# A change to a kernel

A Trainium2 kernel in raw Bass. Each change is traced through the code before it is run; then its result is given, and at the end why.

## The inputs

From the reference program:

~~~python
D_MODEL = 1024
BATCH = 1
SEQ = 512
DEPTH = 2
DEC_BATCH = 8
DEC_SEQ = 8
PAST_LEN = 4096
PAGE_SIZE = 128
POOL_WIDTH = D_MODEL // 2
POOL_WINDOWS = (2, 4, 8, 16)
POOL_GROUPS = len(POOL_WINDOWS)
POOL_GROUP_DIM = POOL_WIDTH // POOL_GROUPS
POOL_BUF = max(POOL_WINDOWS) - 1
RET_WIDTH = D_MODEL - POOL_WIDTH
RET_HEADS = 4
RET_HEAD_DIM = RET_WIDTH // RET_HEADS
RET_CHUNK = 128
ROPE_BASE = 10000.0
IN_WIDTH = POOL_WIDTH + 4 * RET_WIDTH
N_EXPERT_GROUPS = 4
EXPERTS_PER_GROUP = 4
N_EXPERTS = N_EXPERT_GROUPS * EXPERTS_PER_GROUP
EXPERT_TOP_K = 2
D_EXPERT = D_MODEL // 4
RMS_EPS = 1e-6
GN_EPS = 1e-5
kernel_name = "hybrid_pool_retention_hmoe_step"
_drawn_inputs = setup_inputs
def setup_inputs(seed: int = 0) -> dict:
    key = jax.random.key(seed)
    ks = jax.random.split(key, 20)
    f32 = jnp.float32
    nrm = lambda k, s, sc: jax.random.normal(k, s, f32) * sc
    return {
        "x_prompt": nrm(ks[0], (BATCH, SEQ, D_MODEL), 1.0),
        "x_sample": nrm(ks[1], (DEC_BATCH, DEC_SEQ, D_MODEL), 1.0),
        "cache_pool": nrm(ks[2], (DEPTH, DEC_BATCH, POOL_BUF, POOL_WIDTH), 1.0),
        "state_ret": nrm(ks[3], (DEPTH, DEC_BATCH, RET_HEADS, RET_HEAD_DIM, RET_HEAD_DIM), 0.5),
        "norm_mix": 1.0 + nrm(ks[4], (DEPTH, D_MODEL), 0.02),
        "w_in": nrm(ks[5], (DEPTH, D_MODEL, IN_WIDTH), D_MODEL ** -0.5),
        "w_pool": nrm(ks[6], (DEPTH, POOL_GROUPS, POOL_GROUP_DIM, POOL_GROUP_DIM), POOL_GROUP_DIM ** -0.5),
        "pool_scale": 1.0 + nrm(ks[7], (DEPTH, POOL_WIDTH), 0.1),
        "ret_gn": 1.0 + nrm(ks[8], (DEPTH, RET_WIDTH), 0.02),
        "w_out": nrm(ks[9], (DEPTH, D_MODEL, D_MODEL), D_MODEL ** -0.5),
        "norm_ffn": 1.0 + nrm(ks[10], (DEPTH, D_MODEL), 0.02),
        "w_router_group": nrm(ks[11], (DEPTH, D_MODEL, N_EXPERT_GROUPS), D_MODEL ** -0.5),
        "b_router_group": nrm(ks[12], (DEPTH, N_EXPERT_GROUPS), 0.01),
        "w_router_expert": nrm(ks[13], (DEPTH, D_MODEL, N_EXPERTS), D_MODEL ** -0.5),
        "b_router_expert": nrm(ks[14], (DEPTH, N_EXPERTS), 0.01),
        "w_gate": nrm(ks[15], (DEPTH, N_EXPERTS, D_MODEL, D_EXPERT), D_MODEL ** -0.5),
        "w_up": nrm(ks[16], (DEPTH, N_EXPERTS, D_MODEL, D_EXPERT), D_MODEL ** -0.5),
        "w_down": nrm(ks[17], (DEPTH, N_EXPERTS, D_EXPERT, D_MODEL), D_EXPERT ** -0.5),
        "norm_final": 1.0 + nrm(ks[18], (D_MODEL,), 0.02),
    }
def setup_inputs(seed=0):
    import zlib
    import numpy as np
    out = dict(_drawn_inputs(seed))
    spreads = {}
    factors = {'ret_gn': 3.214, 'b_router_group': 2.782, 'b_router_expert': 11.819, 'norm_final': 8.385}
    for name, (base, spread) in spreads.items():
        noise = np.random.default_rng([zlib.crc32(name.encode()), seed]).standard_normal(out[name].shape)
        drawn = base * np.exp(spread * noise) if base else spread * noise
        out[name] = __import__('jax').numpy.asarray(drawn.astype(out[name].dtype))
    for name, factor in factors.items():
        out[name] = (out[name] * factor).astype(out[name].dtype)
    return out
~~~

## The kernel

This version passes the check below. Parts that the changes do not touch are left out, as marked.

~~~python
from contextlib import ExitStack
import numpy as np
import concourse.bass as bass
from concourse import mybir
ALU = mybir.AluOpType
ACT = mybir.ActivationFunctionType
AX = mybir.AxisListType
F32 = mybir.dt.float32
F32R = mybir.dt.float32r
BF16 = mybir.dt.bfloat16
I32 = mybir.dt.int32
U32 = mybir.dt.uint32
P = 128
D = 1024
SEQ, DECB, DECS, PAST = 512, 8, 8, 4096
NL = 2
KC = D // P
NT = 5
LAST = NT - 1
NSAMP = DECB * DECS
# ... lines 21 to 24 left out
BUF = 15
# ... lines 26 to 49 left out
def constant_tables():
# ... lines 51 to 55 left out
    pos[:, LAST] = PAST + p % DECS
# ... lines 57 to 71 left out
    def kdecay_sample(first):
        late = np.where(np.arange(NH) >= first, f(DECS), f(0))[None]
        return np.exp(((DECS - 1.0 - (p % DECS)).astype(f)[:, None] - late) * log_g[None]) * scale
# ... lines 75 to 77 left out
    seq_mask = (p[:, None] // DECS == np.arange(DECB)[None]) & (p[:, None] < NSAMP)
    valid = np.ones((P, NT), f)
    valid[NSAMP:, LAST] = 0
    parts = {
        "ident": np.eye(P), "inv": np.broadcast_to(invc[None], (P, NH, 16)),
        "cos": np.cos(ang), "sin": np.sin(ang), "nsin": -np.sin(ang),
        "decay": np.stack([decay(P), decay(DECS)], 1),
        "cosT": np.concatenate([np.cos(ang)[:, :LAST]] * 2, 2).transpose(2, 1, 0),
        "sinT": np.concatenate([np.sin(ang)[:, :LAST], -np.sin(ang)[:, :LAST]], 2).transpose(2, 1, 0),
        "gneps": np.stack([row_eps(P), by_half(row_eps(DECS))], 1),
# ... lines 88 to 92 left out
        "quarters": p[:, None] % 32 == np.arange(20)[None],
# ... lines 94 to 106 left out
    chunk = np.exp(f(P) * log_g), np.exp(f(DECS) * log_g)
    return at, np.concatenate(cols, 1).astype(f), tri.astype(f), chunk
def build(nc, a, o):
# ... lines 110 to 114 left out
    with ctx:
# ... lines 116 to 121 left out
        def tile(name, shape, dt=F32, off=None):
            size = int(np.prod(shape[1:])) * (2 if dt == BF16 else 4)
            return nc.alloc_sbuf_tensor_at(name, shape, dt, offset=place(size) if off is None else off)
# ... lines 125 to 133 left out
        cpT = tile("cpT", [P, NH, DECB * BUF], off=gn_at + 2048)
        wr_padded = tile("wr", [P, KC * 20 + 12])
        wr = wr_padded[:, 0:KC * 20].rearrange("p (k n) -> p k n", k=KC)
# ... lines 137 to 144 left out
        wgu = [tile(f"wgu{s}", [P, KC, 2 * F], off=slot_at[s]) for s in range(3)]
        wdn = [tile(f"wdn{s}", [P, 2, D], off=slot_at[s] + 16 * 1024) for s in range(3)]
        gul = [tile(f"gul{s}", [P, KC, 2 * F], F32R, off=slot_at[s]) for s in range(3)]
        dnl = [tile(f"dnl{s}", [P, 2, D], F32R, off=slot_at[s] + 16 * 1024) for s in range(3)]
        z = tile("z", [P, NT, 4, PW], off=shared)
        x_in = tile("x_in", [P, KC, SEQ + NSAMP], off=shared)
        raw = [tile(f"raw{i}", [P, PW], off=shared + 40 * 1024 + 2048 * i) for i in range(RAW)]
        region = place(40 * 1024)
# ... lines 153 to 159 stand in the diff
        hgTh = tile("hgTh", [P, KC, P], F32R, off=region + 4096 * 6)
        hgTl = tile("hgTl", [P, KC, P], F32R, off=region + 4096 * 7)
        act = tile("act", [P, F], off=region + 4096 * 9)
        actTh = tile("actTh", [P, 2, P], F32R, off=region + 4096 * 9 + 1024)
        actTl = tile("actTl", [P, 2, P], F32R, off=region + 4096 * 9 + 2048)
        endTh = tile("endTh", [P, 2, P], F32R, off=region + 4096)
        endTl = tile("endTl", [P, 2, P], F32R, off=region + 4096 + 1024)
        pidx = tile("pidx", [P, NT * NE], U32, off=region + 4096 * 9 + 3072)
        tidx = tile("tidx", [P, NT * NE], U32, off=region + 4096 * 9 + 3072 + 320)
        tmpf = tile("tmpf", [P, NT * NE], off=region + 4096 * 9 + 3072 + 640)
        rowidx = tile("rowidx", [P, 2, NE], U32)
        tab = region + 4096 * 3
# ... lines 172 to 182 left out
        hgT = tile("hgT", [P, KC, P], off=region + 4096 * 6)
        actT = tile("actT", [P, 2, P], off=region + 4096 * 9 + 1024)
# ... lines 185 to 201 left out
        lg = route("lg", [P, NT, 20])
        gd = route("gd", [P, NT, 4])
        gds = route("gds", [P, NT, 4])
        brms = route("brms", [P, NT, 20])
# ... lines 206 to 210 left out
        both = route("both", [P, 2, NT, NE], BF16)
# ... lines 212 to 237 left out
        still = tile("still", [P, P], BF16)
        s0_at = [place(4096) for i in range(2)]
        s0 = [tile(f"s0{h}", [P, DECB, P], off=(s0_at + [region + 20 * 1024, region + 24 * 1024])[h]) for h in range(NH)]
        s0_end = [tile(f"s0_end{h}", [P, DECB, P], off=s0_at[h]) for h in range(LATE)]
        kv_end = tile("kv_end", [P, 2 * LATE, P], off=region + 32 * 1024)
        s_out = [s0[2], tile("s_out3", [P, DECB, P], off=region + 32 * 1024)]
# ... lines 244 to 263 left out
        gu3_at, dn3_at = (s0_at[0], d_at), (gn_at, region + 4096 * 8)
# ... lines 265 to 269 left out
        ps = [twin[i // 2][:, i % 2, :] for i in range(8)]
        xn_d = nc.dram_tensor("xn_d", (SEQ + NSAMP, D), F32).ap()
        y_d = nc.dram_tensor("y_d", (2 * TOK, D), F32).ap()
        kv_d = nc.dram_tensor("kv_d", (NSAMP, 2 * LATE, P), F32).ap()
        def sem(name):
            return ctx.enter_context(nc.semaphore(name))
        cst_ld = sem("cst_ld"); row_ld = [sem(f"row_ld{t}") for t in range(NT)]; gain_ld = sem("gain_ld"); gcol_ld = sem("gcol_ld")
        small_ld = sem("small_ld"); raw_ld = [sem(f"raw_ld{i}") for i in range(RAW)]
        s0_ld = [sem(f"s0_ld{h}") for h in range(NH)]; gu_ld = [[sem(f"gu_ld{s}_{h}") for h in range(2)] for s in range(3)]
        dn_ld = [[sem(f"dn_ld{s}_{k}") for k in range(2)] for s in range(3)]
        gu3_ld = [sem(f"gu3_ld{h}") for h in range(2)]; dn3_ld = [sem(f"dn3_ld{k}") for k in range(2)]
        gat = [sem(f"gat{i}") for i in range(3)]
# ... lines 282 to 289 stand in the diff
        xmm = sem("xmm"); xw = sem("xw"); xw_part = sem("xw_part"); z_part = sem("z_part"); z_sum = sem("z_sum"); sg_done = sem("sg_done")
        ut_done = sem("ut_done"); uT_done = sem("uT_done"); win_done = sem("win_done"); d_done = sem("d_done")
        yp_done = sem("yp_done"); phi = sem("phi"); plo = sem("plo")
        rope = sem("rope"); kd_done = sem("kd_done"); qk_tr = sem("qk_tr"); qk_ev = sem("qk_ev")
        sc_mm = sem("sc_mm"); sc_ev = sem("sc_ev"); o_mm = sem("o_mm"); kv_mm = sem("kv_mm");         st_ready = sem("st_ready"); gn_st = sem("gn_st"); gn_rt = sem("gn_rt")
        gn_free = sem("gn_free"); on_done = sem("on_done"); on_tr = sem("on_tr"); ohi = sem("ohi"); olo = sem("olo")
        vb_done = sem("vb_done"); skv_mm = sem("skv_mm"); s_new = sem("s_new"); s_late = sem("s_late"); qm_done = sem("qm_done"); lgq_mm = sem("lgq_mm"); lgq_out = sem("lgq_out")
        names_p = sem("names_p"); names_b = sem("names_b"); rstd_done = sem("rstd_done"); lg_mm = sem("lg_mm"); exp_out = sem("exp_out")
        xg_done = sem("xg_done")
        taken_done = sem("taken_done"); pos_mm = sem("pos_mm")
        tab_ready = sem("tab_ready"); tab_mm = sem("tab_mm"); tidx_done = sem("tidx_done"); most_done = sem("most_done")
        ghi = sem("ghi"); glo = sem("glo"); gpe = sem("gpe")
        dhi = sem("dhi"); dlo = sem("dlo"); dpe = sem("dpe")
        t_mm = sem("t_mm"); hg_hi = sem("hg_hi"); hg_lo = sem("hg_lo"); silu_done = sem("silu_done")
        act_done = sem("act_done"); at_mm = sem("at_mm"); at_hi = sem("at_hi"); at_lo = sem("at_lo")
        yA = sem("yA"); yV = sem("yV")
        comb = sem("comb"); gdiag_done = sem("gdiag_done"); sum_mm = sem("sum_mm")
        ov = [{k: sem(f"ov{L}_{k}") for k in ("ld", "g", "t", "h", "gu", "s", "a", "at", "aT", "d", "y", "sc")}
              for L in range(NL)]
        dve_chain = sem("dve_chain"); pool_chain = sem("pool_chain")
        def c(name, *shape):
            v = cst[:, at[name][0]:at[name][1]]
            if len(shape) == 1:
                return v.rearrange("p (a b) -> p a b", a=shape[0])
            if len(shape) == 2:
                return v.rearrange("p (a b c) -> p a b c", a=shape[0], b=shape[1])
            return v
# ... lines 317 to 326 left out
        def own_queries(h, half):
            return qm[:, h // 2, 2 * (h % 2) + half, :].rearrange("p (b s) -> p b s", s=40)[:, :, 0:DECS]
# ... lines 329 to 344 left out
        def tokens(t):
            return NSAMP if t == LAST else P
# ... lines 347 to 358 left out
        def ffn_hi_done(L):
            return 15 * L + KC
        def ffn_lo_done(L):
            return 15 * L + KC + 1
        def squares(i):
            return 16 * NL + i + 1
        def summed(t):
            return twin[BY_PE[t][0] // 2][0:tokens(t), :, :].rearrange("p a b -> p (a b)")
# ... lines 367 to 375 left out
        def x_there(eng, L, t):
            if L:
                eng.wait_ge(comb, COMBS * (L - 1) + (6, 7, 8, 10, 11)[t])
            else:
                eng.wait_ge(row_ld[t], 16)
                eng.wait_ge(ready0, 4)
# ... lines 382 to 462 left out
        def _(sp):
# ... lines 464 to 468 left out
            def load_gain(n):
                if n:
                    sp.wait_ge(xn_done, 5 * n)
# ... lines 472 to 497 left out
            def overflow(L):
# ... lines 499 to 501 left out
                with sp.If(n > P):
# ... lines 503 to 511 left out
                    for t in range(NT):
                        sp.dma_start(back[t][0:tokens(t), :], y_d[t * P:t * P + tokens(t), :]).then_inc(v["ld"], 16)
                with sp.Else():
                    sp.wait_ge(most_done, L + 1)
            def pool_tables(L):
                if L:
                    sp.wait_ge(comb, COMBS * L)
                sp.dma_start(cpT[:, :, :], a["pool_cols"][L]).then_inc(small_ld, 16)
                sp.dma_start(wpool[:, :, :], a["w_pool"][L]).then_inc(small_ld, 16)
                sp.dma_start(pscale[:, :], a["pool_scale"][L]).then_inc(small_ld, 16)
            def late_tables(L):
                there = small_ld if L else cst_ld
# ... lines 524 to 530 stand in the diff
                sp.wait_ge(dpe, 2 * (NE * L + NE - 2))
                for t in range(NT):
                    sp.dma_start(back[t][0:tokens(t), :], y_d[t * P:t * P + tokens(t), :]).then_inc(gu3_ld[0] if t == 1 else early_ld[min(t, 1)], 16)
            def late_rows(L, t):
                dst = back[LAST][NSAMP:P, :] if t == LAST and L + 1 == NL else term(t, 1)[0:tokens(t), :]
                sp.dma_start(dst, y_d[TOK + t * P:TOK + t * P + tokens(t), :]).then_inc(row_ld[t], 16)
            def store_states(L):
                for h in range(LATE):
                    sp.wait_ge(s_new, LATE * L + h + 1)
# ... lines 540 to 567 left out
            for L in range(NL):
                for s in range(RAW, WIN_STEPS):
# ... lines 570 to 579 left out
                    if s == 20:
                        for t in (3, LAST):
                            z_there(sp, L, 0, t)
                        sp.dma_start(o["new_pool_prompt"][L, 0], unat[P - BUF:P, 3, :]).then_inc(upool_st, 16)
                        sp.dma_start(o["new_pool_sample"][L, :, BUF - DECS:BUF, :], unat[0:NSAMP, LAST, :]).then_inc(upool_st, 16)
# ... lines 585 to 606 left out
                sp.wait_ge(lg_mm, 3 * (L + 1))
# ... lines 608 to 641 left out
                        load_raw(L + 1, s)
                overflow(L)
                for s in range(3):
                    sp.wait_ge(y_sc[s], 16 * EUSES[s] * (L + 1))
                for i, t in enumerate(FINAL if L + 1 == NL else range(NT)):
                    late_rows(L, t)
                    if i == 1 and L + 1 < NL:
                        for s in range(RAW, EARLY[L + 1]):
# ... lines 650 to 657 stand in the diff
        @block.gpsimd
        def _(pool):
            chain = [0]
            def link(ins):
                chain[0] += 1
                ins.then_inc(pool_chain, 1)
                pool.wait_ge(pool_chain, chain[0])
            pool.memset(eps[:, 0:1], EPS_RMS).then_inc(ready0, 1)
            pool.memset(eps[:, 1:2], EPS_GN).then_inc(ready0, 1)
            pool.memset(uT[:, :], 0.0).then_inc(ready0, 1)
            def rotate(L, t, qk):
# ... lines 669 to 675 left out
                last = pool.tensor_tensor(v, ropA[:, :, :, :], ropB[:, :, :, :], ALU.add)
# ... lines 677 to 681 left out
            def rotate_turned(L, h):
# ... lines 683 to 688 left out
                link(pool.tensor_tensor(v, turnA[:, :], turnB[:, :], ALU.add))
            def window(L, g):
# ... lines 691 to 694 left out
                for r in range(g + 1):
# ... lines 696 to 698 left out
                    pool.tensor_tensor(dst[:, lo:UW], src[:, lo:UW], src[:, lo - n:UW - n], ALU.add).then_inc(win_done, 1)
# ... lines 700 to 720 left out
            for L in range(NL):
# ... lines 722 to 748 left out
                for h in range(NH):
                    for half in range(2):
                        last = pool.tensor_copy(own_queries(h, half), qT[:, h, 32 * half:32 * half + 32].rearrange("p (b s) -> p b s", s=DECS))
# ... lines 752 to 763 left out
                for half in range(2):
                    cols = slice(512 * half, 512 * half + 512)
                    pool.wait_ge(xw, 15 * L + NT * (1 + half) + NT)
                    if half == 0:
                        pool.wait_ge(sq_done, 16 * L + 2 * NT)
                    else:
                        pool.wait_ge(sq_done, 16 * L + 3 * NT + 1)
                    pool.tensor_tensor(xn[1][LAST][0:NSAMP, cols], x[0:NSAMP, LAST, cols], gain[0:NSAMP, cols], ALU.mult).then_inc(xg_done, 1)
                pool.wait_ge(lg_mm, 3 * (L + 1))
# ... lines 773 to 816 left out
        def o_hi(eng, L, t):
            eng.wait_ge(on_tr, NT * L + t + 1)
            eng.activation(hT[:, NH:KC, hi_cols(t)], heads(ps[B_ON[t % 2]][:, :])[:, :, 0:tokens(t)], ACT.Copy).then_inc(ohi, 1)
        @block.scalar
        def _(sc):
# ... lines 822 to 824 left out
            def mix_square(L, t):
                x_there(sc, L, t)
                sc.activation(xn[0][t][:, :], x[:, t, :], ACT.Square, accum_out=ss[:, t:t + 1]).then_inc(sq_done, 1)
            def mix_root(L):
                sc.wait_ge(sq_done, 16 * L + NT)
                sc.activation(rms[:, :], ss[:, :], ACT.Sqrt, bias=eps[:, 0:1], scale=1.0 / D).then_inc(rms_done, 1)
            def mix_hi(L, t, halves=range(2)):
                for half in halves:
                    i = 2 * t + half
                    sc.wait_ge(tr_done, 20 * L - 10 + i + 1)
                    sc.activation(hT[:, 4 * half:4 * half + 4, hi_cols(t)],
                                  tr_bank(0, i).rearrange("p (k c) -> p k c", k=4)[:, :, 0:tokens(t)], ACT.Copy).then_inc(hi_done, 1)
            def ffn_square(L, t, half):
# ... lines 838 to 840 left out
                cols = slice(512 * half, 512 * half + 512)
                sc.activation(xn[1][t][:, cols], x[:, t, cols], ACT.Square, accum_out=(ss, ss2)[half][:, t:t + 1]).then_inc(sq_done, 1)
            def ffn_first_half(L):
                sc.wait_ge(sq_done, 16 * L + 2 * NT)
                sc.activation(ssb[:, :], ss[:, :], ACT.Identity, bias=eps[:, 0:1], scale=1.0 / D).then_inc(sq_done, 1)
            def ffn_root(L, t):
                sc.wait_ge(sq_done, 16 * L + 2 * NT + t + 2)
                sc.activation(rms[:, t:t + 1], ss2[:, t:t + 1], ACT.Sqrt, bias=ssb[:, t:t + 1], scale=1.0 / D).then_inc(rms_done, 1)
            def ffn_rows(L, t):
# ... lines 850 to 856 stand in the diff
                n = tokens(t)
                sc.dma_start(xn_d[t * P:t * P + n, :], xn[1][t][0:n, :]).then_inc(xn_st, 16)
            def scaled_rows(L):
                sc.wait_ge(xg_done, 2 * (L + 1))
                sc.wait_ge(rstd_done, 2 * L + 2)
                sc.activation(xn[1][LAST][0:NSAMP, :], xn[1][LAST][0:NSAMP, :], ACT.Copy, scale=rstd[0:NSAMP, LAST:NT]).then_inc(xn_done, 1)
            def late_state(L, h, n):
                sc.wait_ge(skv_mm, 6 * L + LATE_STEPS.index((h, n)) + 1)
# ... lines 865 to 875 left out
            def last_root(i):
                t = FINAL[i]
                n = tokens(t)
                if t in BY_PE:
                    sc.wait_ge(sum_mm, list(BY_PE).index(t) + 1)
                    sc.activation(xn[0][t][0:n, :], summed(t), ACT.Square, accum_out=ss[0:n, t:t + 1]).then_inc(sq_done, 1)
                else:
                    sc.wait_ge(comb, comb_at(t))
                    sc.activation(xn[0][t][:, :], x[:, t, :], ACT.Square, accum_out=ss[:, t:t + 1]).then_inc(sq_done, 1)
                sc.wait_ge(sq_done, squares(i))
                sc.activation(rms[0:n, t:t + 1], ss[0:n, t:t + 1], ACT.Sqrt, bias=eps[0:n, 0:1], scale=1.0 / D).then_inc(rms_done, 1)
# ... lines 887 to 925 left out
            def dn_hi(L, e, s, n, ks=range(2)):
                X = NE * L + e
                for k in ks:
# ... lines 929 to 936 left out
            def rows_hi(L, e, halves=range(2)):
                for half in halves:
                    ks = slice(4 * half, 4 * half + 4)
                    if first(e) and half == 0:
                        sc.wait_ge(t_mm, rows_turned(L, e, 0) - 1)
                        sc.activation(hgTh[:, 0:2, :], ps[3][:, 0:2 * P].rearrange("p (k c) -> p k c", k=2), ACT.Copy).then_inc(hg_hi, 1)
                        ks = slice(2, 4)
                    sc.wait_ge(t_mm, rows_turned(L, e, half))
                    sc.activation(hgTh[:, ks, :], ps[1 + half][:, :].rearrange("p (k c) -> p k c", k=4)[:, ks.start - 4 * half:, :],
# ... lines 946 to 986 left out
                sc.activation(samp[:, :, 1:16], cpT[:, g, :].rearrange("p (b s) -> p b s", b=DECB), ACT.Copy).then_inc(uT_done, 1)
                sc.wait_ge(ut_done, NH * L + g + 1)
                sc.activation(uT[:, 16:16 + SEQ], ps[6][:, :], ACT.Copy).then_inc(uT_done, 1)
                sc.activation(samp[:, :, 16:24], ps[7][:, 0:NSAMP].rearrange("p (b s) -> p b s", b=DECB), ACT.Copy).then_inc(uT_done, 1)
            def pool_hi(L, g):
                sc.wait_ge(small_ld, 96 * L + 64)
                sc.wait_ge(yp_done, NH * L + g + 1)
                sc.activation(hP[:, g, 0:SEQ], ps[6][:, :], ACT.Copy, scale=pscale[:, g:g + 1]).then_inc(phi, 1)
# ... lines 995 to 1001 stand in the diff
                if t == LAST:
                    sc.activation(qT[:, :, :], heads(ps[B_Q][:, :]), ACT.Copy).then_inc(qk_ev, 1)
                sc.activation(kT[:, :, :], heads(ps[B_K][:, :]), ACT.Copy).then_inc(qk_ev, 1)
            def key_decay(L, t):
                sc.wait_ge(rope, NT * L + t + 1)
                if t >= 2:
                    sc.wait_ge(kv_mm, LAST * L + t - 1)
                for h in range(NH):
# ... lines 1010 to 1016 left out
            def first_hi(k):
                raw_there(sc, 0, k)
                sc.activation(hT[:, k, 0:SEQ + NSAMP], x_in[:, k, :], ACT.Copy).then_inc(hi_done, 1)
            sc.dma_start(raw[0][:, :], a["w_in"][0, 0:P, 0:PW]).then_inc(raw_ld[0], 16)
            sc.wait_ge(ready0, 4)
            for L in range(NL):
                if L == 0:
# ... lines 1024 to 1026 left out
                    sc.wait_ge(hi_done, 1)
# ... lines 1028 to 1088 left out
                for t in range(LAST):
                    if t >= 2:
                        logits_out(L, t - 2)
                    ffn_square(L, t, 1)
                    ffn_root(L, t)
                    if t:
                        xn_out(L, t - 1)
                    ffn_rows(L, t)
                xn_out(L, 3)
# ... lines 1098 to 1103 stand in the diff
                table(ACT.Exp)
                sc.wait_ge(taken_done, 2 * L + 2)
                sc.activation(name_p[:, :, :], both[:, :, :, :].rearrange("p k t e -> p (k t) e"), ACT.Copy,
                              scale=c("pair", 2 * NT)[:, 0, 0:1]).then_inc(names_p, 1)
                gu_hi(L, 0, 0, 0)
                late_state(L, 2, 0)
                late_state(L, 3, 0)
                sc.wait_ge(most_done, L + 1)
                sc.activation(gex[:, :, :], gds[:, :, :], ACT.Exp).then_inc(exp_out, 1)
# ... lines 1113 to 1149 left out
            def last_store(i):
                t = FINAL[i]
                sc.wait_ge(xn_done, NT * NL + i + 1)
# ... lines 1153 to 1178 left out
        def _(pe):
            def transposes(L, n, t, halves=range(2)):
                for half in halves:
                    i = 2 * t + half
                    if n:
                        if half == 0 and t >= 2:
                            pe.wait_ge(lo_done, ffn_lo_done(L) + t - 1)
                        if half and t:
                            pe.wait_ge(hi_done, ffn_hi_done(L) + t)
                    elif i >= 3:
                        pe.wait_ge(lo_done, mix_lo_done(L) + i - 2)
# ... lines 1190 to 1201 left out
            def idle_turns(bank, n):
                for _ in range(n):
                    pe.matmul(ps[bank][:, :], still[:, :], over(still[:, :], 4), start=True, stop=True)
# ... lines 1205 to 1208 left out
            def rows_t(s, sem, pair=False):
                for half in range(2):
# ... lines 1211 to 1216 left out
                    if half or sem is t_mm:
                        last.then_inc(sem, 1)
# ... lines 1219 to 1305 left out
            def first_block(s):
                pe.wait_ge(hi_done, s + 1)
                if s:
                    pe.wait_ge(lo_done, s + 2)
# ... lines 1310 to 1315 left out
                pe.wait_ge(lo_done, 1)
# ... lines 1317 to 1321 left out
                pe.wait_ge(lo_done, 2)
# ... lines 1323 to 1325 left out
            def first_tile(L):
# ... lines 1327 to 1331 left out
                pe.wait_ge(hi_done, mix_hi_done(L) + 1)
# ... lines 1333 to 1337 left out
                pe.wait_ge(lo_done, mix_lo_done(L) + 1)
# ... lines 1339 to 1362 left out
            def wout_mm(L, i, t):
# ... lines 1364 to 1367 left out
                if i in (0, 4, 12):
                    wout_bank(L, m)
                if i == 8:
                    pe.wait_ge(olo, NT * L + t + 1)
                h, l = (hP, lP) if k < NH else (hT, lT)
                done = i in XMM_STEPS
                last = tile_mm(pe, ps[B_W[m]][:, :], h[:, k, :], l[:, k, :], wh[S % SPL][:, :], wl[S % SPL][:, :], t, i in (0, 4, 12), done)
                if done:
# ... lines 1376 to 1390 stand in the diff
                    pe.wait_ge(xw, 15 * L + 2 * NT + 2)
                pe.wait_ge(hi_done, ffn_hi_done(L) + t + 1)
                pe.wait_ge(lo_done, ffn_lo_done(L) + t + 1)
                for k in range(KC):
                    q = 32 * (k % 4)
                    last = pe.matmul(ps[7][q:q + 32, t * P:(t + 1) * P], wr_padded[:, 20 * k:20 * k + 32], xT[:, k, t * P:(t + 1) * P],
# ... lines 1397 to 1405 stand in the diff
                if t == 0:
                    pe.wait_ge(plo, 8 * (L + 1))
                else:
                    pe.wait_ge(sc_ev, NT * L + t)
                if t >= 2:
                    pe.wait_ge(st_ready, LAST * L + t - 1)
                if t == LAST:
                    for h in range(NH):
# ... lines 1414 to 1417 left out
            def scores(L, t):
                pe.wait_ge(qk_ev, keys_there(L, t))
                n = tokens(t)
# ... lines 1421 to 1442 left out
            def sample_heads(L, hp):
# ... lines 1444 to 1451 left out
                quarters = [(h, half) for h in (2 * hp, 2 * hp + 1) for half in range(2)]
# ... lines 1453 to 1455 left out
                for h, half in quarters:
                    pe.matmul(out(h, half), scT[0][:, h, 32 * half:32 * half + 32], zq(LAST, "v")[:, h * P:(h + 1) * P], start=True, stop=False)
                for b in range(4):
                    for h, half in quarters:
# ... lines 1460 to 1478 left out
            def own_rows(t):
                n = tokens(t)
                for half in range(2):
                    pe.matmul(ps[BY_PE[t][half]][0:n, :], ident[0:n, 0:n], x[0:n, t, 512 * half:512 * half + 512], start=True, stop=False)
            def gated_rows(t, k, done):
                n = tokens(t)
                for half in range(2):
                    last = pe.matmul(ps[BY_PE[t][half]][0:n, :], gdiag[:, list(BY_PE).index(t), k, 0:n], term(t, k)[:, 512 * half:512 * half + 512],
# ... lines 1487 to 1493 stand in the diff
                    mix_rows(L, 0, (0,))
                    idle_turns(0, 3)
                    first_tile(L)
                    for t in range(1, LAST):
                        pe.wait_ge(lo_done, mix_lo_done(L) + 2 * t + 1)
                        for s in range(EARLY[L]):
                            if t + 1 == LAST and s + 1 == EARLY[L]:
                                pe.wait_ge(lo_done, mix_lo_done(L) + 2 * LAST + 1)
# ... lines 1502 to 1507 left out
                    pe.wait_ge(lo_done, mix_lo_done(L) + 2 * NT)
# ... lines 1509 to 1548 left out
                        sample_heads(L, 1)
                    if i == 5:
                        on_t(pe, L, 0)
                        on_t(pe, L, 1)
                    if i == 6:
                        on_t(pe, L, 2)
                        on_t(pe, L, 3)
                    if i == 7:
                        on_t(pe, L, LAST)
# ... lines 1558 to 1578 stand in the diff
                for u in range(NT):
                    pe.matmul(ps[1][:, u * NE:(NT + 1) * NE], tri[:, P:2 * P], over(taken[:, u, :], NT + 1 - u), start=(u == 0), stop=False)
                for u in range(NT):
                    last = pe.matmul(ps[1][:, u * NE:(u + 1) * NE], tri[:, 0:P], taken[:, u, :], start=False, stop=(u == NT - 1))
                last.then_inc(pos_mm, 1)
                late_new(L, 2, 0)
                pe.wait_ge(names_p, L + 1)
                pe.wait_ge(names_b, 2 * L + 1)
                for i in range(2 * NT):
# ... lines 1588 to 1596 left out
                idle_turns(3, 1)
# ... lines 1598 to 1602 left out
                idle_turns(0, 4)
# ... lines 1604 to 1633 left out
                if L + 1 < NL:
                    end_state(L, 0)
                    end_state(L, 1)
                    idle_turns(0, 4)
# ... lines 1638 to 1645 left out
            idle_turns(B_END[NL - 1][0][0], 4)
            pe.wait_ge(row_ld[3], 16 + 16 * NL)
            gated_rows(3, 1, True)
            idle_turns(B_END[NL - 1][0][0], 4)
# ... lines 1650 to 1652 left out
        def o_lo(ve, L, t):
            ve.wait_ge(ohi, NT * L + t + 1)
            low, cols = lo_part(hT, lT, t)
            ve.tensor_tensor(low[:, NH:KC, cols], heads(ps[B_ON[t % 2]][:, :])[:, :, 0:tokens(t)], hT[:, NH:KC, hi_cols(t)].bitcast(F32),
                             ALU.subtract).then_inc(olo, 1)
        def x_add(ve, L, n, t):
# ... lines 1659 to 1661 left out
            v = x[0:tokens(t), t, half * 512:(half + 1) * 512]
            if t == LAST:
                ve.tensor_tensor(v, v, ps[B_W[m]][NSAMP:P, :], ALU.add).then_inc(xw_part, 1)
                ve.wait_ge(xw_part, 3 * L + n + 1)
            ve.tensor_tensor(v, v, ps[B_W[m]][0:tokens(t), :], ALU.add).then_inc(xw, 1)
        def routing(ve, L, link, gu_lo, rank_tiles):
# ... lines 1668 to 1671 left out
            G = lg[:, :, 0:4]
# ... lines 1673 to 1679 left out
            link(ve.tensor_tensor(of_two[:, :, EPG:], taken, padded[:, :, EPG - 1:EPG - 1 + NE], ALU.add))
            link(ve.tensor_tensor(of_four[:, :, :], of_two[:, :, EPG:], of_two[:, :, EPG - 2:EPG - 2 + NE], ALU.add))
# ... lines 1682 to 1689 left out
            with nc.allow_low_precision(reason="whole numbers: exact below 256, and none above 127 comes below 128"):
                link(ve.tensor_reduce(place_b[:, :, :].rearrange("p i j -> p (i j)"), by_pick, AX.X, ALU.add))
# ... lines 1692 to 1696 left out
            link(ve.tensor_reduce(place_of[:, :], by_pick, AX.X, ALU.add))
            ve.wait_ge(tab_mm, L + 1)
            for w in range(2):
                last = ve.tensor_scalar(rowidx[:, w, :].rearrange("p (j g) -> p g j", g=NG), ps[2][:, w * NE:(w + 1) * NE].rearrange("p (g j) -> p g j", g=NG),
                                        float(NO_ROW), None, ALU.add)
            last.then_inc(tidx_done, 1)
            ve.tensor_tensor(gd[:, :, :], G, wide(col(0), 4), ALU.subtract)
            link(ve.tensor_tensor(picked[:, :, :, :], both[:, :, :, :], over(lg[:, :, 4:20], 2), ALU.mult))
            link(ve.tensor_reduce(small[:, 1:3, :].rearrange("p k t -> p (k t)"), by_pick, AX.X, ALU.add))
# ... lines 1706 to 1711 left out
            ve.tensor_reduce(col(8), gex[:, :, :], AX.X, ALU.add)
            link(ve.tensor_tensor(col(9), col(6), col(7), ALU.add))
# ... lines 1714 to 1717 left out
        def later_turns(ve, v):
# ... lines 1719 to 1724 left out
            link(ve.tensor_reduce(turn1[:, :], reached[:, :, :], AX.X, ALU.add))
            link(ve.tensor_scalar(in_turn[:, :], turn1[:, :], -float(P), float(P), ALU.mult, ALU.add))
            link(ve.tensor_tensor(in_turn[:, :], in_turn[:, :], place_of[:, :], ALU.add))
# ... lines 1728 to 1738 left out
            link(ve.scalar_tensor_tensor(out=rows, in0=byslot[:, :, 1, :], scalar=float(P), in1=rows, op0=ALU.mult, op1=ALU.add))
            link(ve.scalar_tensor_tensor(out=rows, in0=rows, scalar=-float(P), in1=empty, op0=ALU.add, op1=ALU.add))
# ... lines 1741 to 1744 left out
            for turn in range(NT):
                one_turn = slice(turn * NE, (turn + 1) * NE)
                last = ve.tensor_tensor(tidx[:, one_turn].rearrange("p (j g) -> p g j", g=NG), small_tab[:, one_turn].rearrange("p (g j) -> p g j", g=NG),
                                        tmpf[:, one_turn].rearrange("p (g j) -> p g j", g=NG), ALU.add)
            last.then_inc(v["a"], 1)
        @block.vector
        def _(ve):
# ... lines 1752 to 1756 left out
            def mix_lo(L, t, halves=range(2)):
                for half in halves:
                    i = 2 * t + half
                    ve.wait_ge(hi_done, mix_hi_done(L) + i + 1)
                    ks = slice(4 * half, 4 * half + 4)
                    low, cols = lo_part(hT, lT, t)
                    ve.tensor_tensor(low[:, ks, cols], tr_bank(0, i).rearrange("p (k c) -> p k c", k=4)[:, :, 0:tokens(t)],
                                     hT[:, ks, hi_cols(t)].bitcast(F32), ALU.subtract).then_inc(lo_done, 1)
            def first_lo(k):
                if k:
                    ve.wait_ge(hi_done, k + 1)
                last = ve.tensor_tensor(hT[:, k, LO_LAST], x_in[:, k, HI_LAST], hT[:, k, HI_LAST].bitcast(F32), ALU.subtract)
                if k == 0:
                    last.then_inc(lo_done, 1)
                    w_lo(0, 0)
                ve.tensor_tensor(lT[:, k, 0:SEQ], x_in[:, k, 0:SEQ], hT[:, k, 0:SEQ].bitcast(F32), ALU.subtract).then_inc(lo_done, 1)
            def mix_scale(L):
                ve.wait_ge(rms_done, 6 * L + 1)
# ... lines 1775 to 1777 left out
            def ffn_rows(L, t):
                ve.wait_ge(tr_done, 20 * L + 2 * t + 2)
                ve.tensor_copy(xT[:, 4:8, t * P:(t + 1) * P], tr_bank(1, 2 * t + 1).rearrange("p (k c) -> p k c", k=4)).then_inc(lo_done, 1)
            def ffn_scale(L, t):
                ve.wait_ge(rms_done, 6 * L + 2 + t)
# ... lines 1783 to 1788 left out
            def xn_rows(L, t):
                if t == 0:
                    ve.wait_ge(gain_ld, 64 * L + 16)
                ve.scalar_tensor_tensor(out=xn[1][t][:, :], in0=x[:, t, :], scalar=rstd[:, t:t + 1], in1=gain[:, :],
                                        op0=ALU.mult, op1=ALU.mult).then_inc(xn_done, 1)
            def bias_scale(L, tiles):
                n = tiles.stop - tiles.start
                return ve.tensor_tensor(brms[:, tiles, :], over(rbias[:, :], n), rms[:, tiles].unsqueeze(2).to_broadcast([P, n, 20]), ALU.mult)
            def rank_tiles(L, tiles):
                n = tiles.stop - tiles.start
                ve.wait_ge(lg_mm, 3 * L + (1 if tiles.stop < NT else 2))
# ... lines 1800 to 1808 stand in the diff
                wide = [P, 5 * n, 4, 4]
                link(ve.tensor_tensor(duel[:, rows, :, :], by_four.unsqueeze(3).to_broadcast(wide), over(by_four, 4, 2), ALU.subtract))
                link(ve.tensor_tensor(duel[:, rows, :, :], duel[:, rows, :, :], over(c("tie", 4), 5 * n), ALU.is_ge))
                return ve.tensor_reduce(rank[:, tiles, :].rearrange("p t (r a) -> p (t r) a", a=4), duel[:, rows, :, :], AX.X, ALU.add)
            def last_norm():
                ve.wait_ge(gain_ld, 64 * (NL - 1) + 32)
                by_ve = [t for t in FINAL if t not in BY_PE]
                late_sum(NL - 1, by_ve[0], 1)
                late_sum(NL - 1, by_ve[1], 2)
                for i, t in enumerate(FINAL):
                    if i == 1:
                        late_sum(NL - 1, by_ve[2], 3)
                    n = tokens(t)
                    ve.wait_ge(rms_done, 6 * NL + i + 1)
                    link(ve.reciprocal(rstd[0:n, t:t + 1], rms[0:n, t:t + 1]))
                    ve.scalar_tensor_tensor(out=xn[0][t][0:n, :], in0=summed(t) if t in BY_PE else x[:, t, :], scalar=rstd[0:n, t:t + 1],
                                            in1=gain[0:n, :], op0=ALU.mult, op1=ALU.mult).then_inc(xn_done, 1)
# ... lines 1826 to 1837 left out
            def dn_lo(L, e, s, ks=range(2)):
                for k in ks:
                    ve.wait_ge(dhi, (NE * L + e) * 2 + (k + 1))
                    ve.tensor_tensor(dn_chunk(dnl, dnl3, e, s, k), dn_chunk(wdn, wdn3, e, s, k), dn_split(e, k)[:, :].bitcast(F32), ALU.subtract).then_inc(dlo, 1)
            def rows_lo(L, e):
                for half in range(2):
                    ks = slice(4 * half, 4 * half + 4)
                    if first(e) and half == 0:
# ... lines 1846 to 1848 left out
                        ks = slice(2, 4)
                    ve.wait_ge(hg_hi, rows_split(L, e, half))
                    ve.tensor_tensor(hgTl[:, ks, :], ps[1 + half][:, :].rearrange("p (k c) -> p k c", k=4)[:, ks.start - 4 * half:, :],
                                     hgTh[:, ks, :].bitcast(F32), ALU.subtract).then_inc(hg_lo, 1)
# ... lines 1853 to 1859 left out
            def expert(L, e, s, n):
# ... lines 1861 to 1874 left out
                    gu_lo(L, e + 1, (s + 1) % 3, range(ahead_of_act, 4))
                if not first(e) and not final(e):
                    y_evac(L, e - 1, (s + 2) % 3, n[0])
                ve.wait_ge(at_hi, X + 1)
                high, low = at_split(e)
                ve.tensor_tensor(low[:, :, :], ps[5][:, 0:F].rearrange("p (k c) -> p k c", k=2), high[:, :, :].bitcast(F32),
                                 ALU.subtract).then_inc(at_lo, 1)
                if final(e):
# ... lines 1883 to 1889 stand in the diff
            ve.memset(on[LAST][NSAMP:P, :, :], 0.0)
            def z_evac(L, g, tiles):
                for t in tiles:
                    m = 5 * g + t
                    ve.wait_ge(zmm, 25 * L + m + 1)
                    dst = unat[:, t, :] if g == 0 else z[:, t, g - 1, :]
                    if g == 1:
                        ve.tensor_copy(dst, ps[m % ZB][:, :]).then_inc(zfree[m % ZB], 1)
                    else:
                        ve.tensor_scalar(dst, ps[m % ZB][:, :], rstd[:, t:t + 1], None, ALU.mult).then_inc(zfree[m % ZB], 1)
            def z_last(L, g):
# ... lines 1901 to 1903 left out
                ve.scalar_tensor_tensor(out=dst, in0=ps[m % ZB][NSAMP:P, :], scalar=rstd[0:NSAMP, LAST:NT], in1=dst,
                                        op0=ALU.mult, op1=ALU.add).then_inc(zfree[m % ZB] if g < 4 else z_sum, 1)
# ... lines 1906 to 1926 left out
            def first_term(L, t):
                n = tokens(t)
                return ve.scalar_tensor_tensor(out=back[t][0:n, :], in0=back[t][0:n, :], scalar=pgate[0:n, 0, t:t + 1], in1=x[0:n, t, :],
                                               op0=ALU.mult, op1=ALU.add)
# ... lines 1931 to 1933 left out
            def late_sum(L, t, first_done, cols=slice(0, D)):
                n = tokens(t)
                ve.wait_ge(row_ld[t], 16 + 16 * (L + 1))
                ve.wait_ge(comb, COMBS * L + first_done)
                ve.scalar_tensor_tensor(out=x[0:n, t, cols], in0=term(t, 1)[0:n, cols], scalar=pgate[0:n, 1, t:t + 1], in1=back[t][0:n, cols],
                                        op0=ALU.mult, op1=ALU.add).then_inc(comb, 1)
# ... lines 1940 to 1943 left out
            def group_stats(L, t):
# ... lines 1945 to 1952 left out
                ve.scalar_tensor_tensor(out=gnv[:, :], in0=c("gneps", 2)[:, int(t == LAST), :], scalar=msq[:, t:t + 1], in1=mv[:, :, 1],
                                        op0=ALU.mult, op1=ALU.add).then_inc(gn_st, 1)
            def state(L, t):
# ... lines 1956 to 1958 left out
                for h in range(NH):
                    if t == 0:
                        last = ve.tensor_copy(st[:, h, :], ps[B_KV][:, h * P:(h + 1) * P])
                    else:
                        last = ve.scalar_tensor_tensor(out=st[:, h, :], in0=st[:, h, :], scalar=float(chunk_decay[0][h]),
                                                       in1=ps[B_KV][:, h * P:(h + 1) * P], op0=ALU.mult, op1=ALU.add)
                last.then_inc(st_ready, 1)
                ve.wait_ge(st_ready, LAST * L + t + 1)
            def group_norm(L, t):
# ... lines 1968 to 1970 left out
                for h in range(NH):
# ... lines 1972 to 1975 left out
                    last = ve.tensor_scalar(on[t][0:tokens(t), h, :], bank[rows, i * P:(i + 1) * P], mv[rows, i, 0:1], gnrs[rows, i:i + 1],
                                            ALU.subtract, ALU.mult)
                last.then_inc(gn_free, 1)
            def gated(L, t):
# ... lines 1980 to 1982 left out
                n = tokens(t)
                ve.tensor_tensor(on[t][0:n, :, :], on[t][0:n, :, :], heads(zq(t, "g"))[0:n, :, :], ALU.mult).then_inc(on_done, 1)
            def sample_state(L, h):
                ve.wait_ge(skv_mm, 6 * L + 4 + h + 1)
                for n in range(2):
                    v = s0_end[h][:, 4 * n:4 * n + 4, :]
                    last = ve.scalar_tensor_tensor(out=v, in0=v, scalar=float(chunk_decay[1][h]),
                                                   in1=ps[B_END[L][h][n]][:, :].rearrange("p (b e) -> p b e", b=4), op0=ALU.mult, op1=ALU.add)
                last.then_inc(s_new, 1)
            ve.wait_ge(ready0, 4)
            for L in range(NL):
# ... lines 1994 to 2013 left out
                else:
                    ve.wait_ge(gcol_ld, 16)
                    raw_there(ve, 0, 0)
                    ve.tensor_copy(hT[:, 0, 0:SEQ + NSAMP], x_in[:, 0, :]).then_inc(hi_done, 1)
                    ve.wait_ge(hi_done, 1)
# ... lines 2019 to 2078 left out
                ve.tensor_tensor(wr[:, :, :], wr[:, :, :], gcol[:, 1, L, :].unsqueeze(2).to_broadcast([P, KC, 20]), ALU.mult)
                ve.memset(lg[NSAMP:P, LAST, :], 0.0)
# ... lines 2081 to 2124 left out
_INS = ["x_prompt", "x_sample", "cache_pool", "state_ret", "norm_mix", "w_in", "w_pool", "pool_scale", "ret_gn", "w_out",
        "norm_ffn", "w_router_group", "b_router_group", "w_router_expert", "b_router_expert", "w_gate", "w_up", "w_down",
        "norm_final"]
_OUTS = [("y_prompt", (1, SEQ, D)), ("y_sample", (DECB, DECS, D)), ("new_pool_prompt", (NL, 1, BUF, PW)),
         ("new_ret_prompt", (NL, P, NH, P)), ("new_pool_sample", (NL, DECB, BUF, PW)), ("new_ret_sample", (NL, NH, P, DECB, P))]
def kernel(**inputs):
# ... lines 2131 to 2137 left out
    host.update(cst=cst, tri=tri.astype(ml_dtypes.bfloat16))
# ... lines 2139 to 2146 left out
    caches = host["cache_pool"].reshape(NL, DECB * BUF, NH, P)
# ... lines 2148 to 2165 left out
~~~

## The check

Each version is built for the chip and then run in the instruction-level simulator with its race detector on. The run must end, and the outputs must be finite and agree with the reference within bounds. A version can fail by a data race, a semaphore race, a deadlock, NaN or inf, wrong values, a read of memory that it has not written, or a refusal by the build. The simulator fills memory that was never written with NaN and refuses most reads of bytes that still belong to an earlier tile. The race detector takes semaphore waits and drains, with what follows from them, as order. Queue order serves between TensorE's matmuls and transposes, except in the row-tile case below; on another engine it does not order a compute instruction's write after an earlier compute instruction's read, whatever the distance. It also counts as data races, when nothing orders them, two engines on one PSUM bank and 32-partition quadrant, reads included; two matmuls from different row tiles of one tiling mode into one bank and quadrant; and two Pool instructions in which different Q7 cores both read or both write the same 16 partitions, the cores being counted from each operand's start partition. A wait on an engine's compute instruction covers its earlier compute instructions. Most reads of SBUF or PSUM bytes last written under another tensor's name are refused, padding included.

## Change 1, to the kernel above

~~~diff
--- before.py
+++ after.py
@@ -153,7 +153,7 @@
         hT = tile("hT", [P, KC, TOK], F32R, off=region)
         lT = tile("lT", [P, KC, TOK], F32R, off=region + 20 * 1024)
         xT = tile("xT", [P, KC, TOK], off=region)
-        lgq = tile("lgq", [P, 3, P], off=region + 28 * 1024)
+        lgq = tile("lgq", [P, LAST, P], off=region + 28 * 1024)
         qm = tile("qm", [P, 2, 4, 160], off=region)
         hg = [tile(f"hg{i}", [P, D], off=region + 4096 * i) for i in range(3)]
         y = [tile(f"y{i}", [P, D], off=region + 4096 * (3 + i)) for i in range(3)]
@@ -282,8 +282,7 @@
         early_ld = [sem("early_ld0"), sem("early_ld1")]
         xn_st = sem("xn_st"); upool_st = sem("upool_st"); st_st = sem("st_st")
         s0_st = sem("s0_st"); late_st = sem("late_st"); y_sc = [sem(f"y_sc{i}") for i in range(3)]
-        out_st = sem("out_st")
-        ready0 = sem("ready0"); sq_done = sem("sq_done"); rms_done = sem("rms_done"); xn_done = sem("xn_done")
+        ready0 = sem("ready0"); still_set = sem("still_set"); sq_done = sem("sq_done"); rms_done = sem("rms_done"); xn_done = sem("xn_done")
         tr_done = sem("tr_done"); hi_done = sem("hi_done"); lo_done = sem("lo_done")
         whi = sem("whi"); wlo = sem("wlo"); wpe = sem("wpe"); zmm = sem("zmm")
         zfree = [sem(f"zfree{i}") for i in range(ZB)]
@@ -524,7 +523,7 @@
                 sp.dma_start(gnrow[:, :], a["ret_gn"][L].partition_broadcast(P)).then_inc(there, 16)
                 sp.dma_start(wr[:, :, :], a["w_router"][L]).then_inc(there, 16)
                 sp.dma_start(rbias[:, :], a["b_router"][L].partition_broadcast(P)).then_inc(there, 16)
-                sp.dma_start(o["new_pool_sample"][L, :, 0:BUF - DECS, :], a["cache_pool"][L, :, DECS:BUF, :]).then_inc(out_st, 16)
+                sp.dma_start(o["new_pool_sample"][L, :, 0:BUF - DECS, :], a["cache_pool"][L, :, DECS:BUF, :]).then_inc(upool_st, 16)
             def early_rows(L):
                 for e in range(NE - 7, NE - 4):
                     sp.wait_ge(y_sc[e % 3], 16 * (EUSES[e % 3] * L + e // 3 + 1))
@@ -650,8 +649,7 @@
                             load_raw(L + 1, s)
             sp.wait_ge(row_ld[FINAL[-1]], 16 + 16 * NL)
             store_states(NL - 1)
-            sp.wait_ge(out_st, 16 * NL)
-            sp.wait_ge(upool_st, 32 * NL)
+            sp.wait_ge(upool_st, 48 * NL)
             sp.wait_ge(st_st, 16 * NL)
             sp.wait_ge(s0_st, 16 * LATE * NL)
             sp.wait_ge(late_st, 64 * NL)
@@ -850,7 +848,7 @@
                 sc.wait_ge(tr_done, 20 * L + 2 * t + 1)
                 sc.activation(xT[:, 0:4, t * P:(t + 1) * P], tr_bank(1, 2 * t).rearrange("p (k c) -> p k c", k=4), ACT.Copy).then_inc(hi_done, 1)
             def logits_out(L, t):
-                sc.wait_ge(lgq_mm, 3 * L + t + 1)
+                sc.wait_ge(lgq_mm, LAST * L + t + 1)
                 sc.activation(lgq[:, t, :], ps[7][:, t * P:(t + 1) * P], ACT.Copy).then_inc(lgq_out, 1)
             def xn_out(L, t):
                 sc.wait_ge(xn_done, NT * L + t + 1)
@@ -995,7 +993,7 @@
                 sc.activation(hP[:, g, HI_LAST], ps[7][:, 0:NSAMP], ACT.Copy, scale=pscale[:, g:g + 1]).then_inc(phi, 1)
             def qk_evac(L, t):
                 if t == 0:
-                    sc.wait_ge(upool_st, 32 * (L + 1))
+                    sc.wait_ge(upool_st, 48 * (L + 1))
                 else:
                     sc.wait_ge(sc_mm, NT * L + t)
                 sc.wait_ge(qk_tr, NT * L + t + 1)
@@ -1098,6 +1096,7 @@
                 logits_out(L, 2)
                 ffn_square(L, LAST, 1)
                 ffn_rows(L, LAST)
+                logits_out(L, 3)
                 ffn_root(L, LAST)
                 scaled_rows(L)
                 xn_out(L, LAST)
@@ -1376,15 +1375,12 @@
                     last.then_inc(xmm, 1)
                 elif t == LAST:
                     last.then_inc(wpe, 1)
-            def logits(L, t, ks=range(KC)):
-                out = ps[1][:, 0:20] if t == 3 else ps[7][0:NSAMP, 0:20]
-                pe.wait_ge(hi_done, ffn_hi_done(L) + t + 1)
-                for k in ks:
-                    if k == 4:
-                        pe.wait_ge(lo_done, ffn_lo_done(L) + t + 1)
-                    last = pe.matmul(out, xT[:, k, t * P:t * P + tokens(t)], wr[:, k, :], start=(k == 0), stop=(k == KC - 1))
-                if ks[-1] == KC - 1:
-                    last.then_inc(lg_mm, 1)
+            def last_logits(L):
+                pe.wait_ge(hi_done, ffn_hi_done(L) + NT)
+                pe.wait_ge(lo_done, ffn_lo_done(L) + NT)
+                for k in range(KC):
+                    last = pe.matmul(ps[2][0:NSAMP, 0:20], xT[:, k, LAST * P:LAST * P + NSAMP], wr[:, k, :], start=(k == 0), stop=(k == KC - 1))
+                last.then_inc(lg_mm, 1)
             def quarter_logits(L, t):
                 if t == 0:
                     pe.wait_ge(wlo, W_STEPS * L + WIN_STEPS + 12)
@@ -1397,9 +1393,10 @@
                                      start=(k < 4), stop=(k >= 4))
                 last.then_inc(lgq_mm, 1)
             def sum_logits(L, t):
-                pe.wait_ge(lgq_out, 3 * L + t + 1)
-                last = pe.matmul(ps[0][:, 20 * t:20 * t + 20], lgq[:, t, :], c("quarters"), start=True, stop=True)
-                if t == 2:
+                pe.wait_ge(lgq_out, LAST * L + t + 1)
+                out = ps[0][:, 20 * t:20 * t + 20] if t < 3 else ps[1][:, 0:20]
+                last = pe.matmul(out, lgq[:, t, :], c("quarters"), start=True, stop=True)
+                if t >= 2:
                     last.then_inc(lg_mm, 1)
             def qk_t(L, t):
                 pe.wait_ge(rope, NT * L + t + 1)
@@ -1487,7 +1484,7 @@
                                      start=False, stop=done)
                 if done:
                     last.then_inc(sum_mm, 1)
-            pe.wait_ge(ready0, 4)
+            pe.wait_ge(still_set, 1)
             idle_turns(7, 11)
             for L in range(NL):
                 if L:
@@ -1558,21 +1555,21 @@
                 for t in range(NT):
                     for i in range(2 * KC - SPL, 2 * KC - 2):
                         wout_mm(L, i, t)
+                    if t >= 3:
+                        sum_logits(L, t - 3)
                     wout_mm(L, 2 * KC - 2, t)
                     wout_mm(L, 2 * KC - 1, t)
-                    if t >= 2:
-                        quarter_logits(L, t - 2)
                     if t:
                         ffn_rows(L, t - 1)
                     if t >= 2:
-                        sum_logits(L, t - 2)
-                idle_turns(3, 2)
+                        quarter_logits(L, t - 2)
+                idle_turns(3, 1)
                 ffn_rows(L, LAST)
-                logits(L, 3, range(4))
+                sum_logits(L, 2)
+                quarter_logits(L, 3)
                 idle_turns(3, 1)
-                logits(L, 3, range(4, KC))
-                idle_turns(3, 1)
-                logits(L, LAST)
+                last_logits(L)
+                sum_logits(L, 3)
                 late_old(L, 2, 0)
                 idle_turns(3, 2)
                 pe.wait_ge(taken_done, 2 * L + 1)
@@ -1800,9 +1797,9 @@
                 if tiles.stop < NT:
                     last = ve.tensor_tensor(lg[:, tiles, :], ps[0][:, 0:20 * n].rearrange("p (t n) -> p t n", n=20), brms[:, tiles, :], ALU.add)
                 else:
-                    ve.tensor_tensor(lg[:, 3, :], ps[1][:, 0:20], brms[:, 3, :], ALU.add)
+                    ve.tensor_tensor(lg[0:NSAMP, LAST, :], ps[2][0:NSAMP, 0:20], brms[0:NSAMP, LAST, :], ALU.add)
                     ve.wait_ge(lg_mm, 3 * L + 3)
-                    last = ve.tensor_tensor(lg[0:NSAMP, LAST, :], ps[7][0:NSAMP, 0:20], brms[0:NSAMP, LAST, :], ALU.add)
+                    last = ve.tensor_tensor(lg[:, 3, :], ps[1][:, 0:20], brms[:, 3, :], ALU.add)
                 link(last)
                 by_four = lg[:, tiles, :].rearrange("p t (r a) -> p (t r) a", a=4)
                 rows = slice(5 * tiles.start, 5 * tiles.stop)
@@ -1883,7 +1880,7 @@
                     dn_lo(L, e, s, (1,))
                     y_evac(L, e - 1, (s + 2) % 3, n[0])
                     early_sum(L, 1)
-            ve.memset(still[:, :], 0.0)
+            ve.memset(still[:, :], 0.0).then_inc(still_set, 1)
             ve.memset(wr_padded[:, KC * 20:KC * 20 + 12], 0.0)
             ve.memset(msq[:, LAST:NT], 1.0)
             ve.memset(x[NSAMP:P, LAST, :], 0.0).then_inc(ready0, 1)
~~~

### Trace

1. Hunks in order.
   - `lgq` grows from `[P, 3, P]` to `[P, LAST, P]` at `region + 28 * 1024`.
   - `out_st` goes, and `still_set` is new.
   - The `new_pool_sample` cache copy in `late_tables` now increments `upool_st`. The final waits become `upool_st >= 48 * NL`.
   - `logits_out` waits on `lgq_mm` at `LAST * L + t + 1`.
   - `qk_evac` waits for `48 * (L + 1)`.
   - ScalarE gains `logits_out(L, 3)` after `ffn_rows(L, LAST)`.
   - `logits` becomes `last_logits`, writing `ps[2]`. `sum_logits` takes t = 3 into `ps[1]` and increments `lg_mm` for t = 2 and 3.
   - PE's first wait becomes `still_set >= 1`.
   - The PE tile loop is reordered, with fewer idle turns.
   - `rank_tiles` reads `ps[2]` first and `ps[1]` second.
   - The memset of `still` increments `still_set`.

2. Size of `lgq`. The new bytes per partition are 4*128*4 = 2048, covering region+28672 to region+30720. `hgTl` holds 28K to 32K, `s0[3]` ends at 28K, `kv_end` starts at 32K, and `xT` starts at region. If TOK is 640, as columns for 512 prompt rows and two sets of 64 suggest, `lT` has 2560 bytes per k. Then `lgq` covers bytes 8192 to 10239 of `lT`, all inside k = 3. The output projection reads `lT` only where k >= NH = 4 (`(hP, lP) if k < NH else (hT, lT)`), so it reads nothing there. The added slice is k = 3, columns 512 to 639, while the printed `lT` writes stop at SEQ. `hgTl` is written only after `hg_hi`, hence after `t_mm`, which PE issues after `sum_logits(L, 3)`. The next-layer write to `lT` follows still later PE work. The growth closes.

3. Could PE need more than `still`? `idle_turns(7, 11)` reads only `still`, whose memset carries the increment. The other `ready0` contents are the `eps` columns, `uT`, `x[NSAMP:P, LAST]`, and the `msq` and `wr_padded` padding written ahead of that memset. `quarter_logits` for k = 7 reads columns 140 to 171, with padding at 160 to 171. It comes behind `lo_done` waits on later VectorE work, and such a wait covers the earlier memset. `uT` and its windows are written by Pool and reach PE through later semaphores. Count 4 on `ready0` is unchanged for the engines that still wait on it. Closed.

4. `upool_st`. Per layer there are two stores at `s == 20` and one cache copy, so 16+16+16 = 48. Layer 0 ends at 48, layer 1 at 96 = `48 * NL`. Both intermediate waits ask for the full layer sum, so no partial count of several DMAs is used. Could the layer-1 copy meet the layer-0 wait in `qk_evac(0, 0)`? The same function loads `wr` just before it. `wr` is read by layer 0's logits matmuls, so the layer-1 load has to follow `lg_mm`, which descends from ScalarE work later than `qk_evac(0, 0)`. The call sites of `late_tables` are left out. The printed lines give no cycle: the copy itself waits for nothing from `qk_evac`.

5. `lgq` counts. `quarter_logits` runs for t = 0, 1, 2 in the loop and t = 3 after it, four increments per layer, matching `LAST * L`. `logits_out` runs at t = 2 (index 0), t = 3 (1), then 2, then 3, also four. In layer 1 the waits are 5, 6, 7, 8 on both. `lg_mm` gets +1 at `sum_logits(2)`, +1 at `last_logits`, +1 at `sum_logits(3)`, three per layer, agreeing with `3 * (L + 1)` on Pool and SP. `rank_tiles` waits 3L+1, then 3L+2 before reading `ps[2]`, then 3L+3 before `ps[1]`. The producers match in that order.

6. Bank 7: does PE write t+1 while ScalarE reads t? The PE order is: t=2: quarter(0). t=3: sum(0), waiting `lgq_out >= 1`, then quarter(1). t=4: sum(1), waiting 2, then quarter(2). After the loop: sum(2), waiting 3, then quarter(3), and finally sum(3), waiting 4. Each quarter follows the evacuation of the one before. The Trainium skill (the PSUM page) says any two engines on one bank and quadrant collide, even at disjoint columns; here the waits separate them. Columns 384 to 511 for t = 3 fit the bank, and its `start` clears bits, not data.

7. Bank 0. Sum(0) now stands between steps 13 and 14 of tile 3, where an accumulation is open. Could that output bank be bank 0? In the passing code sum(0)'s result stayed in bank 0 across the projections of tiles 3 and 4 and was read later, so neither projection used it. Closed.

8. Bank 2. `last_logits` waits for `ffn_hi_done(L) + NT` and `ffn_lo_done(L) + NT`. Those follow the transposes of LAST, which need LAST's finished `x`, hence the last projection reads; they also cover the evacuations of the transpose banks. M is 64 with fp32 output in 20 columns, legal. VectorE reads rows 0 to 63 after `lg_mm` 3L+2. A printed later user, the table result in `ps[2]`, comes after the ranking. `late_old(L, 2, 0)` stands behind `sum_logits(L, 3)` and its bank is left out.

9. Deadlock by the new order? At PE t=2, `ffn_rows(1)` precedes quarter(0); ScalarE does `ffn_rows(1)` then `logits_out(0)`. At PE t=3, sum(0) needs that only. At t=4 `ffn_rows(3)`, then quarter(2); ScalarE does `ffn_rows(3)`, `xn_out(3)`, `logits_out(2)`. Then PE transposes LAST, and ScalarE takes its half and waits for quarter(3), which needs `hi_done` and `lo_done` of tile 3 only. `last_logits` needs ScalarE's `ffn_rows(LAST)`, standing before `logits_out(3)`. Sum(2) is now after the transposes of LAST, so `lg_mm` 3L+1 arrives later. VectorE would have to rank before adding LAST's rows for a cycle; those calls are left out, and no printed line puts them so.

10. The idle turn after the loop. It writes bank 3 without the old preceding wait for `lgq_out` 3. The transposes of tile 3 required its `x`, so the projection read of tile 3 is done, and quarter(2) waits for three evacuations on each side. The bank tables are left out, so a user of bank 3 newer than that cannot be shown; the later idle turn in the old code already stood beside unfinished evacuations of LAST.

11. Values. `quarters` sums rows 32q+j for j under 20, and rows 20 to 31 of each quadrant are multiplied by zero and finite. Tile 3 gets the same fp32 sum as tiles 0 to 2, with `brms[:, 3]` added. The LAST tile gets its own bias on 64 rows, with the rest zeroed by the printed memset of `lg`.

12. No fault follows from the printed lines. The riskiest new access is `last_logits` in `ps[2]`, with the reads of it; the waits for NT `hi_done` and `lo_done`, and `lg_mm` 3L+2, close it. What remains open is the hidden bank of `late_old` and the history of bank 3. The forecast is a pass.

Verdict before the run: it passes the check (chance of passing: 80 in 100).

### Result

The version passed the check. It also gave the right result on a Trainium2 chip.

## Why change 1 passed

A near version failed with a data race:

~~~text
PsumBankConflict: PSUM bank conflict (core 0): PE WRITE(ps3) and the earlier Activation READ(ps3) both use PSUM bank 7, partitions 0-31, and nothing orders them: the earlier instruction is Activation instruction #176 and engine PE is only synchronized with Activation instructions through #175.
Prior Instruction I-2104 : ACT Activation wait:S[lgq_mm]>=4 out=[dt.float32@lgq_88_set+384:[[512, 128], [1, 128]]] in=[dt.float32@ps3_set+896:[[1024, 128], [1, 128]], 0, 1, 0] func=ActivationFunctionType.Copy  update:S[lgq_out]++1
[cut]
~~~

From that version to this one:

~~~diff
--- before.py
+++ after.py
@@ -1380,5 +1380,5 @@
                 pe.wait_ge(lo_done, ffn_lo_done(L) + NT)
                 for k in range(KC):
-                    last = pe.matmul(ps[7][0:NSAMP, 0:20], xT[:, k, LAST * P:LAST * P + NSAMP], wr[:, k, :], start=(k == 0), stop=(k == KC - 1))
+                    last = pe.matmul(ps[2][0:NSAMP, 0:20], xT[:, k, LAST * P:LAST * P + NSAMP], wr[:, k, :], start=(k == 0), stop=(k == KC - 1))
                 last.then_inc(lg_mm, 1)
             def quarter_logits(L, t):
@@ -1798,5 +1798,5 @@
                     last = ve.tensor_tensor(lg[:, tiles, :], ps[0][:, 0:20 * n].rearrange("p (t n) -> p t n", n=20), brms[:, tiles, :], ALU.add)
                 else:
-                    ve.tensor_tensor(lg[0:NSAMP, LAST, :], ps[7][0:NSAMP, 0:20], brms[0:NSAMP, LAST, :], ALU.add)
+                    ve.tensor_tensor(lg[0:NSAMP, LAST, :], ps[2][0:NSAMP, 0:20], brms[0:NSAMP, LAST, :], ALU.add)
                     ve.wait_ge(lg_mm, 3 * L + 3)
                     last = ve.tensor_tensor(lg[:, 3, :], ps[1][:, 0:20], brms[:, 3, :], ALU.add)
~~~

The easiest place to break is the gap on PE between `quarter_logits(L, 3)` and `sum_logits(L, 3)`. The first fills `ps[7]`, and ScalarE's `logits_out(L, 3)` reads it. PE learns of that read only from `pe.wait_ge(lgq_out, LAST * L + t + 1)` inside `sum_logits(L, 3)`, which stands after `last_logits(L)`. The `hi_done` wait in `last_logits` covers ScalarE only through `ffn_rows(L, LAST)`, issued just before `logits_out(L, 3)`.

The near version wrote `last_logits` to `ps[7]`. Its message names ScalarE instruction #176, `wait:S[lgq_mm]>=4`, reading bank 7, while PE was synchronized only through #175. The reader's columns 384 to 511 and the writer's 0 to 19 are disjoint, yet still conflict. The rule is in the check, the message and the Trainium skill's PSUM page: any two engines in one bank and quadrant need an order. `ps[2][0:NSAMP, 0:20]` moves the write to another bank, and VectorE's read moves with it, behind `lg_mm` at 3L+2.

In the kernel before the change, the LAST logits could use `ps[7]`, because `sum_logits(L, 2)` had already waited for the last `lgq_out`. The PSUM page reports hardware errors for such collisions; no chip run of the near version is shown.

The trace in hindsight. The forecast was right. Step 8 decided it, with step 6 beside it: `last_logits` is in `ps[2]`, and every `quarter_logits` follows the evacuation of the one before. Step 6 passes from quarter(3) to sum(3) without naming `last_logits` between them, so the reason for leaving bank 7 was never stated. Step 2 rested on an inferred TOK. Steps 4, 8, 9 and 10 leaned on left-out call sites and bank tables. The pass settles, for the simulator, the hidden bank of `late_old`, the history of bank 3 and the order of VectorE's ranking; the chip run shows only a right result.

To carry over. When a change adds one more PSUM evacuation by another engine, check every PE write to that bank between the producing matmul and PE's wait on that evacuation, disjoint columns included.
